# Encoder layer: gated depthwise convolution, dilated-window attention, output projection

A Trainium2 kernel in Tile, and a series of changes to it. Each change is traced through the code, then its result is given.

The kernel runs 18 weight groups of 32 k-tiles: 14 input-projection groups (conv, agv, qk, gate) and four `out` groups. Weight pairs are loaded into tag `raw`, split by ScalarE and VectorE into high and low parts, and multiplied on TensorE into four `acc` banks, which `evacuate` empties into `c4` tiles. Convolution, layer norm, attention heads and gating are Python generators, of which `pump()` writes a few steps after each k-tile under DVE and ACT budgets. The three dilation patterns are folded into one softmax by a bias that holds the log of the pattern count. Semaphores come from the framework's tracking of tile accesses, and a tile's slot is reused after all its accesses.

## The reference

~~~python
import math
import jax, jax.numpy as jnp
from jax import lax
import numpy as np
D_MODEL = 4096
BATCH = 1
SEQ = 256
DEPTH = 1
MIX_WIDTH = D_MODEL
CONV_WIDTH_CH = MIX_WIDTH // 2
ATTN_HEADS = 16
HEAD_DIM = 128
ATTN_WIDTH = ATTN_HEADS * HEAD_DIM
CONV_KERNEL = 31
DILATED_PATTERNS = ((128, 1), (512, 4), (2048, 16))
ATTN_BLOCK = 128
REL_BUCKETS = 32
REL_MAX_DISTANCE = 1024
NORM_EPS = 1e-6
LN_EPS = 1e-5
NEG_INF = -1e30
IN_SPLITS = (CONV_WIDTH_CH, CONV_WIDTH_CH, CONV_WIDTH_CH,
             ATTN_WIDTH, ATTN_WIDTH, ATTN_WIDTH, ATTN_WIDTH)
IN_WIDTH = sum(IN_SPLITS)
kernel_name = "hybrid_conformer_conv_dilated_window_attn_encoder"
def rms_norm(x, g, eps=NORM_EPS):
    xf = x.astype(jnp.float32)
    y = xf * lax.rsqrt(jnp.mean(xf * xf, axis=-1, keepdims=True) + eps) * g.astype(jnp.float32)
    return y.astype(x.dtype)
def t5_relative_bucket(rel):
    half = REL_BUCKETS // 2
    exact = half // 2
    n = jnp.abs(rel)
    nf = jnp.maximum(n, 1).astype(jnp.float32)
    large = exact + (jnp.log(nf / exact) / math.log(REL_MAX_DISTANCE / exact)
                     * (half - exact)).astype(jnp.int32)
    large = jnp.minimum(large, half - 1)
    return jnp.where(rel > 0, half, 0) + jnp.where(n < exact, n, large)
def dilated_window_attention(q, k, v, rel_bias, dilation, radius):
    B, S, H, Dh = q.shape
    L = S // dilation
    N = B * dilation
    def to_sub(t):
        return t.reshape(B, L, dilation, H, Dh).transpose(0, 2, 1, 3, 4).reshape(N, L, H, Dh)
    qs, ks, vs = to_sub(q), to_sub(k), to_sub(v)
    bq = min(ATTN_BLOCK, L)
    nb = -(-L // bq)
    Lp = nb * bq
    bk = bq + 2 * radius
    qs = jnp.pad(qs, ((0, 0), (0, Lp - L), (0, 0), (0, 0))).reshape(N, nb, bq, H, Dh)
    kpad = ((0, 0), (radius, radius + Lp - L), (0, 0), (0, 0))
    key_idx = (jnp.arange(nb) * bq)[:, None] + jnp.arange(bk)[None, :]
    kb = jnp.pad(ks, kpad)[:, key_idx]
    vb = jnp.pad(vs, kpad)[:, key_idx]
    rel = jnp.arange(bk)[None, :] - radius - jnp.arange(bq)[:, None]
    bias = rel_bias[t5_relative_bucket(rel * dilation)]
    bias = bias.transpose(2, 0, 1).astype(jnp.float32)
    key_pos = key_idx - radius
    valid = (jnp.abs(rel) <= radius)[None] & ((key_pos >= 0) & (key_pos < L))[:, None, :]
    s = jnp.einsum('nbqhd,nbkhd->nbhqk', qs.astype(jnp.float32), kb.astype(jnp.float32))
    s = s * (Dh ** -0.5) + bias
    s = jnp.where(valid[None, :, None], s, NEG_INF)
    lse = jax.nn.logsumexp(s, axis=-1)
    p = jnp.exp(s - lse[..., None])
    o = jnp.einsum('nbhqk,nbkhd->nbqhd', p, vb.astype(jnp.float32))
    o = o.reshape(N, Lp, H, Dh)[:, :L]
    lse = lse.transpose(0, 1, 3, 2).reshape(N, Lp, H)[:, :L]
    o = o.reshape(B, dilation, L, H, Dh).transpose(0, 2, 1, 3, 4).reshape(B, S, H, Dh)
    lse = lse.reshape(B, dilation, L, H).transpose(0, 2, 1, 3).reshape(B, S, H)
    return o, lse
def longnet_mixture(q, k, v, rel_bias):
    outs, lses = [], []
    for window, dilation in DILATED_PATTERNS:
        o, l = dilated_window_attention(q, k, v, rel_bias, dilation, window // (2 * dilation))
        outs.append(o)
        lses.append(l)
    w = jax.nn.softmax(jnp.stack(lses, axis=0), axis=0)
    return jnp.sum(w[..., None] * jnp.stack(outs, axis=0), axis=0)
def conformer_conv(u, glu_gate, w_dw, b_dw, ln_g, ln_b):
    a = u * jax.nn.sigmoid(glu_gate)
    c = lax.conv_general_dilated(
        a, w_dw[:, None, :].astype(a.dtype), window_strides=(1,),
        padding=[(CONV_KERNEL // 2, CONV_KERNEL // 2)],
        dimension_numbers=('NWC', 'WIO', 'NWC'), feature_group_count=a.shape[-1]) + b_dw
    cf = c.astype(jnp.float32)
    mu = jnp.mean(cf, axis=-1, keepdims=True)
    var = jnp.mean(jnp.square(cf - mu), axis=-1, keepdims=True)
    cn = (cf - mu) * lax.rsqrt(var + LN_EPS) * ln_g.astype(jnp.float32) + ln_b.astype(jnp.float32)
    return jax.nn.silu(cn).astype(u.dtype)
def setup_inputs(seed: int = 0) -> dict:
    key = jax.random.key(seed)
    ks = jax.random.split(key, 12)
    f32 = jnp.float32
    x = jax.random.normal(ks[0], (BATCH, SEQ, D_MODEL), f32)
    norm_g = 1.0 + 0.02 * jax.random.normal(ks[1], (DEPTH, D_MODEL), f32)
    w_in = jax.random.normal(ks[2], (DEPTH, D_MODEL, IN_WIDTH), f32) * D_MODEL ** -0.5
    q_norm_g = 1.0 + 0.02 * jax.random.normal(ks[3], (DEPTH, HEAD_DIM), f32)
    k_norm_g = 1.0 + 0.02 * jax.random.normal(ks[4], (DEPTH, HEAD_DIM), f32)
    rel_bias = 0.5 * jax.random.normal(ks[5], (REL_BUCKETS, ATTN_HEADS), f32)
    conv_w = jax.random.normal(ks[6], (DEPTH, CONV_KERNEL, CONV_WIDTH_CH), f32) * CONV_KERNEL ** -0.5
    conv_b = 0.02 * jax.random.normal(ks[7], (DEPTH, CONV_WIDTH_CH), f32)
    conv_ln_g = 1.0 + 0.02 * jax.random.normal(ks[8], (DEPTH, CONV_WIDTH_CH), f32)
    conv_ln_b = 0.02 * jax.random.normal(ks[9], (DEPTH, CONV_WIDTH_CH), f32)
    w_out = jax.random.normal(ks[10], (DEPTH, MIX_WIDTH, D_MODEL), f32) * MIX_WIDTH ** -0.5
    return {"x": x, "norm_g": norm_g, "w_in": w_in, "q_norm_g": q_norm_g, "k_norm_g": k_norm_g,
            "rel_bias": rel_bias, "conv_w": conv_w, "conv_b": conv_b, "conv_ln_g": conv_ln_g,
            "conv_ln_b": conv_ln_b, "w_out": w_out}
def reference(x, norm_g, w_in, q_norm_g, k_norm_g, rel_bias, conv_w, conv_b, conv_ln_g,
              conv_ln_b, w_out):
    B, S, _ = x.shape
    split_pts = list(np.cumsum(IN_SPLITS)[:-1])
    for l in range(DEPTH):
        xn = rms_norm(x, norm_g[l])
        h = jnp.einsum('bsd,de->bse', xn, w_in[l])
        c_val, c_glu, c_gate, q, k, v, a_gate = jnp.split(h, split_pts, axis=-1)
        conv_out = conformer_conv(c_val, c_glu, conv_w[l], conv_b[l], conv_ln_g[l], conv_ln_b[l])
        conv_out = conv_out * jax.nn.silu(c_gate)
        q = rms_norm(q.reshape(B, S, ATTN_HEADS, HEAD_DIM), q_norm_g[l])
        k = rms_norm(k.reshape(B, S, ATTN_HEADS, HEAD_DIM), k_norm_g[l])
        v = v.reshape(B, S, ATTN_HEADS, HEAD_DIM)
        attn = longnet_mixture(q, k, v, rel_bias).astype(x.dtype).reshape(B, S, ATTN_WIDTH)
        attn_out = attn * jax.nn.silu(a_gate)
        mixed = jnp.concatenate([conv_out, attn_out], axis=-1)
        x = x + jnp.einsum('bse,ed->bsd', mixed, w_out[l])
    return x
_drawn_inputs = setup_inputs
def setup_inputs(seed=0):
    import zlib
    import numpy as np
    out = dict(_drawn_inputs(seed))
    spreads = {}
    factors = {'norm_g': 7.086,
     'q_norm_g': 8.0,
     'k_norm_g': 8.0,
     'conv_b': 5.978,
     'conv_ln_g': 8.0,
     'conv_ln_b': 8.0}
    for name, (base, spread) in spreads.items():
        noise = np.random.default_rng([zlib.crc32(name.encode()), seed]).standard_normal(out[name].shape)
        drawn = base * np.exp(spread * noise) if base else spread * noise
        out[name] = __import__('jax').numpy.asarray(drawn.astype(out[name].dtype))
    for name, factor in factors.items():
        out[name] = (out[name] * factor).astype(out[name].dtype)
    return out
~~~

## The kernel

This version passes the check below.

~~~python
import math
from collections import deque
from contextlib import ExitStack
import numpy as np
import concourse.bass as bass
import concourse.tile as tile
from concourse import mybir
from concourse.masks import make_identity
from concourse._compat import with_exitstack
F32 = mybir.dt.float32
F32R = mybir.dt.float32r
AF = mybir.ActivationFunctionType
ALU = mybir.AluOpType
AX = mybir.AxisListType
P = 128
S = 256
D = 4096
KT = D // P
NH = 16
DH = 128
CW = 2048
TAPS = 31
MID = TAPS // 2
NORM_EPS = 1e-6
LN_EPS = 1e-5
SCALE = DH ** -0.5
NEG = -1e30
RB = 32
NDEL = 2 * S
DVE_STEP, ACT_STEP = 950, 1400
AHEAD = 3
SQUARES = {(c, 2 + s): [(c, s)] for c in range(1, 7) for s in range(2)}
SQUARES |= {(1, s): [(0, s)] for s in range(2)} | {(7, s): [(7, s)] for s in range(2)}
EVAC_TABLE = {"conv": AF.Sigmoid, "agv": AF.Silu, "gate": AF.Silu}
C_VAL, C_GLU, C_GATE, C_Q, C_K, C_V, C_AG = (2048 * i for i in range(7))
def _bias_index():
    out = np.zeros((RB + 1, NDEL), np.float32)
    half, exact, dmax = RB // 2, RB // 4, 1024
    for m in range(NDEL):
        d = m - (S - 1)
        n = abs(d)
        if n < exact:
            b = n
        else:
            b = exact + int(
                np.float32(np.log(np.float32(n) / np.float32(exact)))
                / np.float32(math.log(dmax / exact))
                * np.float32(half - exact)
            )
            b = min(b, half - 1)
        b += half if d > 0 else 0
        out[b, m] = 1.0
        c = int(n <= 64) + int(n % 4 == 0 and n <= 256) + int(n % 16 == 0 and n <= 1024)
        out[RB, m] = math.log(c) if c else NEG
    return out
class Lane:
    def __init__(self, width):
        self.gens = deque()
        self.width = width
    def add(self, gen):
        self.gens.append(gen)
    def step(self, left):
        spent = 0
        for gen in list(self.gens)[: self.width]:
            if min(left) <= 0:
                break
            try:
                cost = next(gen) or 0
            except StopIteration:
                self.gens.remove(gen)
                continue
            cost = cost if isinstance(cost, tuple) else (cost, 0)
            for i in range(2):
                left[i] -= cost[i]
            spent += sum(cost)
        return spent
@with_exitstack
def layer_kernel(
    ctx: ExitStack,
    tc: tile.TileContext,
    x,
    norm_g,
    w_in,
    q_norm_g,
    k_norm_g,
    rel_bias,
    conv_w,
    conv_b,
    conv_ln_g,
    conv_ln_b,
    w_out,
    bias_index,
    out,
):
    nc = tc.nc
    xs = x[0].rearrange("(s p) d -> p s d", p=P)
    w_in, w_out = w_in[0], w_out[0]
    const = ctx.enter_context(tc.tile_pool(name="const", bufs=1))
    sb = ctx.enter_context(tc.tile_pool(name="sb", bufs=1))
    ps = ctx.enter_context(tc.tile_pool(name="ps", bufs=1, space=bass.MemoryType.PSUM))
    def t4(name):
        return sb.tile([P, 4, 256], F32, tag="c4", bufs=15, name=name)
    def t2(name):
        return sb.tile([P, 512], F32, tag="t2", bufs=6, name=name)
    def h2(name):
        return t2(name).rearrange("p (a b) -> p a b", a=2)
    def side(name):
        return ps.tile([P, 512], F32, tag="side", bufs=4, name=name)
    ident = const.tile([P, P], F32, name="ident")
    make_identity(nc, ident)
    ones = const.tile([P, P], F32, name="ones")
    nc.vector.memset(ones, 1.0 / CW)
    def transpose(dst, src):
        n = src.shape[0]
        nc.tensor.transpose(dst, src, ident[:n, :n])
    def rsqrt(src, shape, mul, eps, name):
        n = int(np.prod(shape[1:]))
        tag = "rs_small" if n <= 32 else "rs_big"
        v = sb.tile(shape, F32, tag=tag, bufs=6, name=name + "v")
        r = sb.tile(shape, F32, tag=tag, bufs=6, name=name + "r")
        t = sb.tile(shape, F32, tag=tag, bufs=6, name=name + "t")
        cost = 60 + n
        nc.vector.tensor_scalar(v, src, mul, eps, op0=ALU.mult, op1=ALU.add)
        yield cost
        nc.scalar.activation(r, v, AF.Sqrt)
        yield
        nc.vector.reciprocal(r, r)
        nc.vector.tensor_mul(t, r, r)
        yield 3 * cost
        nc.vector.tensor_mul(t, t, v)
        nc.vector.tensor_scalar(t, t, -0.5, 1.5, op0=ALU.mult, op1=ALU.add)
        nc.vector.tensor_mul(r, r, t)
        yield 3 * cost
        return r
    warm = const.tile([P, 1], F32, name="warm")
    nc.scalar.copy(warm, ones[:, 0:1])
    g_rows = const.tile([KT, P], F32, name="g_rows")
    nc.scalar.dma_start(g_rows, norm_g[0].rearrange("(r p) -> r p", p=P))
    g_cols = const.tile([P, KT], F32, name="g_cols")
    vec_cols = const.tile([P, P], F32, name="vec_cols")
    layout = {}
    def col(nm, i=0):
        return vec_cols[:, layout[nm] + i : layout[nm] + i + 1]
    n_pairs = KT // 2
    groups = []
    for cb in range(4):
        groups.append(("conv", cb, w_in, C_GLU + 512 * cb, C_VAL + 512 * cb))
    for hg in range(4):
        groups.append(("agv", hg, w_in, C_AG + 512 * hg, C_V + 512 * hg))
        groups.append(("qk", hg, w_in, C_Q + 512 * hg, C_K + 512 * hg))
    for gp in range(2):
        groups.append(("gate", gp, w_in, C_GATE + 1024 * gp, C_GATE + 1024 * gp + 512))
    n_in = len(groups)
    for og in range(4):
        groups.append(("out", og, w_out, 1024 * og, 1024 * og + 512))
    NG = len(groups)
    raw_tiles = {}
    def load_pair(j, pieces=1):
        g, jj = divmod(j, n_pairs)
        if g >= NG:
            return
        kind, idx, w, c0, c1 = groups[g]
        if kind == "out":
            jj = (jj + n_pairs // 2) % n_pairs
        rt = sb.tile([P, 2, 2, 512], F32, tag="raw", bufs=3, name=f"raw{j}")
        raw_tiles[j] = rt
        step = 2 // pieces
        for k in range(0, 2, step):
            for e, c in enumerate((c0, c1)):
                r = 256 * jj + P * k
                nc.sync.dma_start(
                    rt[:, k : k + step, e, :],
                    w[r : r + P * step, c : c + 512].rearrange("(k p) e -> p k e", p=P),
                )
            yield
    w_split = {}
    def split_w(n):
        if n >= NG * KT:
            return
        j, kk = divmod(n, 2)
        src = raw_tiles[j][:, kk].rearrange("p e c -> p (e c)")
        wh = sb.tile([P, 1024], F32R, tag="wh", bufs=AHEAD + 1, name=f"wh{n}")
        wl = sb.tile([P, 1024], F32R, tag="wl", bufs=AHEAD + 1, name=f"wl{n}")
        nc.scalar.copy(wh, src)
        nc.vector.tensor_sub(wl, src, wh.bitcast(F32))
        w_split[n] = (wh, wl)
        if kk == 1:
            del raw_tiles[j]
            list(load_pair(j + 3))
    xh, xl = {}, {}
    def new_split(k, nm):
        h = sb.tile([P, S], F32R, tag="xh", bufs=KT, name=f"{nm}h{k}")
        l = sb.tile([P, S], F32R, tag="xl", bufs=KT, name=f"{nm}l{k}")
        return h, l
    ss = const.tile([P, 2, 8], F32, name="ss")
    x_chunks = {}
    def load_x(c, lo=0, hi=512):
        if lo == 0:
            t = t4(f"x{c}").rearrange("p a b -> p (a b)")
            x_chunks[c] = t.rearrange("p (s d) -> p s d", s=2)
        nc.sync.dma_start(x_chunks[c][:, :, lo:hi], xs[:, :, 512 * c + lo : 512 * c + hi])
    def split_x(k):
        c, kk = divmod(k, 4)
        xc = x_chunks[c]
        pt = side(f"xT{k}")
        for s in range(2):
            transpose(pt[:, P * s : P * s + P], xc[:, s, P * kk : P * kk + P])
        h, l = new_split(k, "x")
        nc.scalar.activation(h, pt[:, :S], AF.Copy, scale=g_cols[:, k : k + 1])
        nc.vector.scalar_tensor_tensor(
            l, pt[:, :S], g_cols[:, k : k + 1], h.bitcast(F32), op0=ALU.mult, op1=ALU.subtract
        )
        xh[k], xl[k] = h, l
        if (c, kk) in SQUARES:
            for c2, s in SQUARES[(c, kk)]:
                junk = t2(f"junk{c2}_{s}")
                nc.scalar.activation(
                    junk, x_chunks[c2][:, s, :], AF.Square, accum_out=ss[:, s, c2 : c2 + 1]
                )
        if kk == 3 and c + 3 < 8:
            load_x(c + 3)
    state = {}
    def finish_rstd():
        tot = const.tile([P, 2], F32, name="sstot")
        nc.vector.reduce_sum(tot, ss, axis=AX.X)
        r = yield from rsqrt(tot, [P, 2], 1.0 / D, NORM_EPS, "rx")
        keep = const.tile([P, 2], F32, name="rstd")
        nc.vector.tensor_copy(keep, r)
        state["rstd"] = [keep[:, s : s + 1] for s in range(2)]
    gqk = const.tile([P, 1], F32, name="gqk")
    wT = const.tile([P, 16, 32], F32, name="wT")
    bias_dram = tc.dram_tile([NH, NDEL], F32, name="bias_dram")
    def setup_gen():
        for _ in range(8):
            yield
        rows = const.tile([P, P], F32, name="rows")
        nc.gpsimd.memset(rows, 0.0)
        r0 = 0
        for nm, src in (
            ("conv_b", conv_b),
            ("ln_g", conv_ln_g),
            ("ln_b", conv_ln_b),
            ("q_g", q_norm_g),
            ("k_g", k_norm_g),
        ):
            n = src.shape[1] // P
            nc.gpsimd.dma_start(rows[r0 : r0 + n, :], src[0].rearrange("(r p) -> r p", p=P))
            layout[nm] = r0
            r0 += n
        cwa = t4("cwa").rearrange("p a b -> p (a b)")
        cwb = t4("cwb").rearrange("p a b -> p (a b)")
        for hh, t in enumerate((cwa, cwb)):
            nc.gpsimd.memset(t, 0.0)
            nc.gpsimd.dma_start(t[0:TAPS, :], conv_w[0][:, 1024 * hh : 1024 * hh + 1024])
        for _ in range(4):
            yield
        pv = side("pvec")
        transpose(pv[:, :P], rows)
        yield
        nc.vector.tensor_copy(vec_cols, pv[:, :P])
        nc.vector.tensor_mul(gqk, col("q_g"), col("k_g"))
        yield
        pw = side("pw")
        for t in range(16):
            src = (cwa if t < 8 else cwb)[0:32, P * (t % 8) : P * (t % 8) + P]
            transpose(pw[:, 32 * t : 32 * t + 32], src)
            if t % 8 == 7:
                yield
        nc.scalar.copy(wT.rearrange("p a b -> p (a b)"), pw)
        yield
        rb = const.tile([RB + 1, NH], F32, name="rb")
        nc.gpsimd.memset(rb, 1.0)
        nc.gpsimd.dma_start(rb[0:RB, :], rel_bias)
        oh = t2("oh")
        nc.gpsimd.dma_start(oh[0 : RB + 1, :], bias_index)
        for _ in range(4):
            yield
        pb = side("pb")
        nc.tensor.matmul(pb[0:NH, :], rb, oh[0 : RB + 1, :], start=True, stop=True)
        yield
        tb = t2("tb")
        nc.scalar.copy(tb[0:NH, :], pb[0:NH, :])
        nc.gpsimd.dma_start(bias_dram, tb[0:NH, :])
        yield
    aT, cT, mixA = {}, {}, {}
    conv_ready = {}
    def backwards(ap):
        *lead, (step, n) = ap.ap
        return bass.AP(
            tensor=ap.tensor, offset=ap.offset + (n - 1) * step, ap=[*lead, [-step, n]]
        )
    def turn(tile_, name, flip=False):
        tmp = t4(name)
        src = tile_.rearrange("p a b -> p (a b)")
        flat = tmp.rearrange("p a b -> p (a b)")
        for s in range(2):
            nc.vector.transpose(flat[:, 512 * s : 512 * s + 512], src[:, 512 * s : 512 * s + 512])
            yield 620
        blocks = flat.rearrange("p (s t b x) -> p s t b x", s=2, t=4, b=4)
        dst = src.rearrange("p (t s a x) -> p s t a x", t=4, s=2, a=4)
        for b in range(4):
            for a in range(4):
                v = blocks[32 * a : 32 * a + 32, :, :, b, :]
                to = 3 - a if flip else a
                nc.scalar.copy(
                    dst[32 * b : 32 * b + 32, :, :, to, :], backwards(v) if flip else v
                )
                if a % 2 == 1:
                    yield 0, 620
    def glu_post(cb, a):
        yield
        yield from turn(a, f"turn_a{cb}")
        aT[cb] = a
        conv_ready[cb] = True
    def conv_gen(cb):
        while cb not in conv_ready:
            yield
        a = aT[cb]
        c = cT[cb] = t4(f"cT{cb}")
        for tp in range(0, 4, 2):
            for t in (tp, tp + 1):
                ch = 4 * cb + t
                nc.vector.tensor_scalar(
                    c[:, t, :], a[:, t, :], wT[:, ch, MID : MID + 1], col("conv_b", ch),
                    op0=ALU.mult, op1=ALU.add,
                )
                yield 335
            for k in range(TAPS):
                sh = k - MID
                if sh == 0:
                    continue
                lo, hi = max(0, -sh), min(S, S - sh)
                for t in (tp, tp + 1):
                    ch = 4 * cb + t
                    nc.vector.scalar_tensor_tensor(
                        c[:, t, lo:hi], a[:, t, lo + sh : hi + sh], wT[:, ch, k : k + 1],
                        c[:, t, lo:hi], op0=ALU.mult, op1=ALU.add,
                    )
                    yield 335
    def bcast4(ap):
        return bass.AP(tensor=ap.tensor, offset=ap.offset, ap=[ap.ap[0], [0, 4], [1, S]])
    def channel_mean(srcs, name):
        tot = sb.tile([P, S], F32, tag="rs_big", bufs=6, name=name + "tot")
        for i, make in enumerate(srcs):
            v = make()
            if i:
                part = sb.tile([P, S], F32, tag="rs_big", bufs=6, name=f"{name}p{i}")
            else:
                part = tot
            nc.vector.reduce_sum(part, v.rearrange("p t s -> p s t"), axis=AX.X)
            yield 1135
            if i:
                nc.vector.tensor_add(tot, tot, part)
                yield 335
        yield
        yield
        pm = side(name + "pm")
        nc.tensor.matmul(pm[:, :S], ones, tot, start=True, stop=True)
        yield
        return pm
    conv_done = {}
    def ln_gen():
        pm = yield from channel_mean([lambda cb=cb: cT[cb] for cb in range(4)], "mu")
        mu = sb.tile([P, S], F32, tag="rs_big", bufs=6, name="mu")
        nc.scalar.copy(mu, pm[:, :S])
        yield
        for cb in range(4):
            nc.vector.tensor_sub(cT[cb], cT[cb], bcast4(mu))
            yield 1135
        def square(cb):
            sq = t4(f"sq{cb}")
            nc.scalar.activation(sq, cT[cb], AF.Square)
            return sq
        pv = yield from channel_mean([lambda cb=cb: square(cb) for cb in range(4)], "va")
        r = yield from rsqrt(pv[:, :S], [P, S], 1.0, LN_EPS, "rc")
        for cb in range(4):
            nc.vector.tensor_mul(cT[cb], cT[cb], bcast4(r))
            yield 1135
        for cb in range(4):
            for t in range(4):
                ch = 4 * cb + t
                nc.scalar.activation(
                    cT[cb][:, t, :], cT[cb][:, t, :], AF.Silu,
                    bias=col("ln_b", ch), scale=col("ln_g", ch),
                )
                if t % 2 == 1:
                    yield 900
            conv_done[cb] = True
    mix_ready = {}
    def gate_post(cb, g):
        yield
        yield from turn(g, f"turn_g{cb}")
        while cb not in conv_done:
            yield
        for t in range(4):
            nc.vector.tensor_mul(cT[cb][:, t, :], cT[cb][:, t, :], g[:, t, :])
            mix_ready[NH + 4 * cb + t] = cT[cb][:, t, :]
            yield 335
    def ag_post(hg, ag):
        yield
        yield from turn(ag, f"turn_ag{hg}")
        mixA[hg] = ag
    vt, qt, kt = {}, {}, {}
    qk_ready = {}
    def qk_norm(hg):
        st = sb.tile([P, 16], F32, tag="rs_small", bufs=6, name=f"ssqk{hg}")
        both = (qt[hg], kt[hg])
        for i, src in enumerate(both):
            sq = t4(f"sq{hg}_{i}")
            nc.scalar.activation(sq, src, AF.Square)
            yield 0, 1000
            yield
            for s in range(2):
                o = 8 * i + 4 * s
                v = sq.rearrange("p a b -> p (a b)")[:, 512 * s : 512 * s + 512]
                nc.vector.reduce_sum(
                    st[:, o : o + 4], v.rearrange("p (h d) -> p h d", h=4), axis=AX.X
                )
                yield 600
        r = yield from rsqrt(st, [P, 16], 1.0 / DH, NORM_EPS, f"rqk{hg}")
        for i, src in enumerate(both):
            for s in range(2):
                v = src.rearrange("p a b -> p (a b)")[:, 512 * s : 512 * s + 512]
                v = v.rearrange("p (h d) -> p h d", h=4)
                a = r[:, 8 * i + 4 * s : 8 * i + 4 * s + 4]
                rb = bass.AP(tensor=a.tensor, offset=a.offset, ap=[a.ap[0], [1, 4], [0, DH]])
                nc.vector.tensor_mul(v, v, rb)
                yield 600
        yield from turn(qt[hg], f"turn_q{hg}", flip=True)
        yield from turn(kt[hg], f"turn_k{hg}")
        yield
        nc.vector.tensor_scalar_mul(kt[hg], kt[hg], gqk)
        yield 650
        qk_ready[hg] = True
    def head_gen(hg, hh):
        h = 4 * hg + hh
        hs = slice(DH * hh, DH * hh + DH)
        while hg not in qk_ready:
            yield
        T = sb.tile([P, 384], F32, tag="toep", bufs=2, name=f"T{h}")
        nc.gpsimd.dma_start(
            T,
            bass.AP(
                tensor=bias_dram.tensor,
                offset=bias_dram.offset + h * NDEL,
                ap=[[1, P], [1, 384]],
            ),
        )
        psc = side(f"psc{h}").rearrange("p (i j) -> p i j", i=2)
        for it in range(2):
            nc.tensor.matmul(
                psc[:, it, :], qt[hg][:, hh, P * it : P * it + P], kt[hg][:, hh, :],
                start=True, stop=True,
            )
        yield
        pr = t2(f"pr{h}")
        pi = pr.rearrange("p (i j) -> p i j", i=2)
        window = bass.AP(tensor=T.tensor, offset=T.offset + P, ap=[T.ap[0], [-P, 2], [1, 256]])
        nc.vector.scalar_tensor_tensor(pi, psc, SCALE, window, op0=ALU.mult, op1=ALU.add)
        nm = sb.tile([P, 2], F32, tag="st", bufs=8, name=f"nm{h}")
        z = sb.tile([P, 2], F32, tag="st", bufs=8, name=f"z{h}")
        nc.vector.reduce_max(nm, pi, axis=AX.X, negate=True)
        yield 1200
        for it in range(2):
            nc.scalar.activation(
                pi[:, it, :], pi[:, it, :], AF.Exp,
                bias=nm[:, it : it + 1], accum_out=z[:, it : it + 1],
            )
        yield 0, 700
        nc.vector.reciprocal(z, z)
        for it in range(2):
            nc.vector.tensor_scalar_mul(pi[:, it, :], pi[:, it, :], z[:, it : it + 1])
        yield 600
        tmp = t2(f"turn_p{h}")
        nc.vector.transpose(tmp, pr)
        yield 620
        blocks = tmp.rearrange("p (i j b x) -> p j i b x", i=2, j=2, b=4)
        dst = pr.rearrange("p (j i a x) -> p j i a x", j=2, i=2, a=4)
        for b in range(4):
            for a in range(4):
                nc.scalar.copy(
                    dst[32 * b : 32 * b + 32, :, :, 3 - a, :],
                    backwards(blocks[32 * a : 32 * a + 32, :, :, b, :]),
                )
            yield 0, 800
        yield
        pT = pr.rearrange("p (j i) -> p j i", j=2)
        po = side(f"po{h}")
        for jt in range(2):
            nc.tensor.matmul(
                po[:, :S], vt[hg][:, jt, hs], pT[:, jt, :], start=jt == 0, stop=jt == 1
            )
        yield
        m = mixA[hg][:, hh, :]
        nc.vector.tensor_mul(m, m, po[:, :S])
        mix_ready[h] = m
        yield 400
    mh, ml = {}, {}
    progress = {"in": -1}
    def mix_split_gen():
        for kk in range(KT):
            while not (kk in mix_ready and progress["in"] >= kk + 2):
                yield
            h, l = new_split(kk, "m")
            src = mix_ready[kk]
            nc.scalar.copy(h, src)
            nc.vector.tensor_sub(l, src, h.bitcast(F32))
            mh[kk], ml[kk] = h, l
            yield 335
    fg, mix_lane, conv_lane = Lane(3), Lane(1), Lane(1)
    fg.add(setup_gen())
    for cb in range(4):
        conv_lane.add(conv_gen(cb))
    conv_lane.add(ln_gen())
    mix_lane.add(mix_split_gen())
    left = [0, 0]
    def pump():
        for i, quota in enumerate((DVE_STEP, ACT_STEP)):
            left[i] = min(left[i] + quota, quota)
        mix_lane.step(left)
        fg.step(left)
        for _ in range(8):
            if not conv_lane.step(left):
                break
    xr_tiles = {}
    def evacuate(g, e, accs):
        kind, idx = groups[g][:2]
        rstd = state.get("rstd")
        if kind == "out":
            for s in range(2):
                t = xr_tiles[(g, e)][:, s, :]
                nc.vector.tensor_add(t, t, accs[s])
                c = groups[g][3 + e]
                eng = nc.sync if g == NG - 1 else nc.gpsimd
                eng.dma_start(out[0][P * s : P * s + P, c : c + 512], t)
            return
        if kind == "conv" and e == 1:
            pair = state["sig"]
        else:
            tile_ = t4(f"{kind}{idx}_{e}")
            pair = tile_.rearrange("p a b -> p (a b)").rearrange("p (s c) -> p s c", s=2)
        for s in range(2):
            t = pair[:, s, :]
            if kind == "conv" and e == 0:
                nc.scalar.activation(t, accs[s], AF.Sigmoid, scale=rstd[s])
                state["sig"], state["sig_tile"] = pair, tile_
            elif kind == "conv":
                nc.vector.scalar_tensor_tensor(t, accs[s], rstd[s], t, op0=ALU.mult, op1=ALU.mult)
            elif kind == "gate" or (kind == "agv" and e == 0):
                nc.scalar.activation(t, accs[s], AF.Silu, scale=rstd[s])
            elif s == 0:
                nc.vector.tensor_scalar_mul(t, accs[s], rstd[s])
            else:
                nc.scalar.activation(t, accs[s], AF.Copy, scale=rstd[s])
        if kind == "conv" and e == 1:
            fg.add(glu_post(idx, state["sig_tile"]))
        elif kind == "gate":
            fg.add(gate_post(2 * idx + e, tile_))
        elif kind == "agv" and e == 0:
            fg.add(ag_post(idx, tile_))
        elif kind == "agv":
            vt[idx] = pair
        elif kind == "qk" and e == 0:
            qt[idx] = tile_
        elif kind == "qk":
            kt[idx] = tile_
            fg.add(qk_norm(idx))
            for hh in range(4):
                fg.add(head_gen(idx, hh))
    accs = {}
    def products(n, e, part):
        g, k = divmod(n, KT)
        if k == 0 and part == 0:
            accs[(g, e)] = [
                ps.tile([P, 512], F32, tag="acc", bufs=4, name=f"acc{g}_{e}_{s}") for s in range(2)
            ]
        if g < n_in:
            h, l = xh[k], xl[k]
        else:
            while k not in mh:
                pump()
            h, l = mh[k], ml[k]
        w = w_split[n][part][:, 512 * e : 512 * e + 512]
        for s in range(2):
            a = accs[(g, e)][s]
            hs, ls = h[:, P * s : P * s + P], l[:, P * s : P * s + P]
            if part == 0:
                nc.tensor.matmul(a, hs, w, start=k == 0, stop=False)
                nc.tensor.matmul(a, ls, w, start=False, stop=False)
            else:
                nc.tensor.matmul(a, hs, w, start=False, stop=k == KT - 1)
        if part == 1:
            if k == KT - 1:
                evacuate(g, e, accs.pop((g, e)))
            if e == 1:
                del w_split[n]
    load_x(0, 0, P)
    first = load_pair(0, pieces=2)
    next(first)
    load_x(0, P, 2 * P)
    list(first)
    load_x(0, 2 * P, 512)
    second = load_pair(1, pieces=2)
    next(second)
    load_x(1, 0, P)
    list(second)
    load_x(1, P, 512)
    list(load_pair(2))
    load_x(2)
    spin = side("spin")
    def spin_up(n):
        for _ in range(n):
            nc.tensor.matmul(spin[:, :P], ones, ones, start=True, stop=True)
    spin_up(5)
    pg = side("pg")
    transpose(pg[:, :KT], g_rows)
    nc.vector.tensor_copy(g_cols, pg[:, :KT])
    split_x(0)
    split_w(0)
    spin_up(4)
    split_x(1)
    for n in range(NG * KT):
        g, k = divmod(n, KT)
        if g == n_in - 1:
            progress["in"] = k
        elif g >= n_in:
            progress["in"] = KT + 2
        if groups[g][0] == "out" and k in (8, 12):
            e = (k - 8) // 4
            c = groups[g][3 + e]
            t = t4(f"xr{g}_{e}").rearrange("p a b -> p (a b)").rearrange("p (s c) -> p s c", s=2)
            nc.gpsimd.dma_start(t, xs[:, :, c : c + 512])
            xr_tiles[(g, e)] = t
        products(n, 0, 0)
        if n == 0:
            split_w(1)
            products(n, 0, 1)
            split_x(2)
            split_w(2)
            split_x(3)
            split_w(3)
            rstd_steps = finish_rstd()
        else:
            if k == KT - 1:
                products(n, 0, 1)
            if k > 0:
                products(n - 1, 1, 0)
                products(n - 1, 1, 1)
            if n + 3 < KT and n > 1:
                split_x(n + 3)
            split_w(n + AHEAD)
            if k < KT - 1:
                products(n, 0, 1)
            else:
                products(n, 1, 0)
                products(n, 1, 1)
            if n == 1:
                split_x(n + 3)
        if k == KT - 3 and groups[g][0] in EVAC_TABLE:
            nc.scalar.activation(warm, ones[:, 0:1], EVAC_TABLE[groups[g][0]])
        if 26 <= n <= 28:
            next(rstd_steps)
        elif n == 29:
            list(rstd_steps)
        pump()
_BIAS_INDEX = _bias_index()
_INS = [
    "x", "norm_g", "w_in", "q_norm_g", "k_norm_g", "rel_bias", "conv_w", "conv_b",
    "conv_ln_g", "conv_ln_b", "w_out",
]
_OUT = ((1, S, D), "float32")
def kernel(**inputs):
    import concourse.bacc as _bacc
    from concourse.bass_utils import run_bass_kernel_spmd as _run
    nc = _bacc.Bacc("TRN2", target_bir_lowering=False, num_devices=1)
    arrays, args = {}, []
    feed = {name: inputs[name] for name in _INS}
    feed["bias_index"] = _BIAS_INDEX
    for name, a in feed.items():
        a = np.ascontiguousarray(a)
        arrays[f"in_{name}_dram"] = a
        args.append(
            nc.dram_tensor(
                f"in_{name}_dram", a.shape, mybir.dt.from_np(a.dtype), kind="ExternalInput"
            ).ap()
        )
    args.append(
        nc.dram_tensor(
            "out_dram", _OUT[0], mybir.dt.from_np(np.dtype(_OUT[1])), kind="ExternalOutput"
        ).ap()
    )
    with tile.TileContext(nc) as tc, tc.manual_schedule():
        layer_kernel(tc, *args)
    r = _run(nc, [arrays], core_ids=[0])
    return r.results[0]["out_dram"]
~~~

## The check

Each version is built for the chip and then run in the instruction-level simulator with its race detector on. The run must end, and the outputs must be finite and agree with the reference within bounds. A version can fail by a data race (a PSUM bank conflict among them), a semaphore race, a deadlock, NaN or inf, wrong values, a read of memory that it has not written, or a refusal by the build. The simulator fills memory that was never written with NaN and refuses most reads of bytes that still belong to an earlier tile. Tile gives a tile its slot at its first write; tiles of one tag take their slots in the order in which the code first writes them, while other ready work may be reordered; a deadlock over slots is found when the kernel is built.

## Change 1, to the kernel above

~~~diff
--- before.py
+++ after.py
@@ -29,6 +29,7 @@
 NDEL = 2 * S
 DVE_STEP, ACT_STEP = 950, 1400
 AHEAD = 3
+RAW = 3
 SQUARES = {(c, 2 + s): [(c, s)] for c in range(1, 7) for s in range(2)}
 SQUARES |= {(1, s): [(0, s)] for s in range(2)} | {(7, s): [(7, s)] for s in range(2)}
 EVAC_TABLE = {"conv": AF.Sigmoid, "agv": AF.Silu, "gate": AF.Silu}
@@ -244,14 +245,14 @@
             ("k_g", k_norm_g),
         ):
             n = src.shape[1] // P
-            nc.gpsimd.dma_start(rows[r0 : r0 + n, :], src[0].rearrange("(r p) -> r p", p=P))
+            nc.sync.dma_start(rows[r0 : r0 + n, :], src[0].rearrange("(r p) -> r p", p=P))
             layout[nm] = r0
             r0 += n
         cwa = t4("cwa").rearrange("p a b -> p (a b)")
         cwb = t4("cwb").rearrange("p a b -> p (a b)")
         for hh, t in enumerate((cwa, cwb)):
             nc.gpsimd.memset(t, 0.0)
-            nc.gpsimd.dma_start(t[0:TAPS, :], conv_w[0][:, 1024 * hh : 1024 * hh + 1024])
+            nc.sync.dma_start(t[0:TAPS, :], conv_w[0][:, 1024 * hh : 1024 * hh + 1024])
         for _ in range(4):
             yield
         pv = side("pvec")
@@ -270,9 +271,9 @@
         yield
         rb = const.tile([RB + 1, NH], F32, name="rb")
         nc.gpsimd.memset(rb, 1.0)
-        nc.gpsimd.dma_start(rb[0:RB, :], rel_bias)
+        nc.sync.dma_start(rb[0:RB, :], rel_bias)
         oh = t2("oh")
-        nc.gpsimd.dma_start(oh[0 : RB + 1, :], bias_index)
+        nc.sync.dma_start(oh[0 : RB + 1, :], bias_index)
         for _ in range(4):
             yield
         pb = side("pb")
@@ -280,7 +281,7 @@
         yield
         tb = t2("tb")
         nc.scalar.copy(tb[0:NH, :], pb[0:NH, :])
-        nc.gpsimd.dma_start(bias_dram, tb[0:NH, :])
+        nc.sync.dma_start(bias_dram, tb[0:NH, :])
         yield
     aT, cT, mixA = {}, {}, {}
     conv_ready = {}
@@ -438,7 +439,7 @@
         while hg not in qk_ready:
             yield
         T = sb.tile([P, 384], F32, tag="toep", bufs=2, name=f"T{h}")
-        nc.gpsimd.dma_start(
+        nc.sync.dma_start(
             T,
             bass.AP(
                 tensor=bias_dram.tensor,
@@ -531,8 +532,7 @@
                 t = xr_tiles[(g, e)][:, s, :]
                 nc.vector.tensor_add(t, t, accs[s])
                 c = groups[g][3 + e]
-                eng = nc.sync if g == NG - 1 else nc.gpsimd
-                eng.dma_start(out[0][P * s : P * s + P, c : c + 512], t)
+                nc.sync.dma_start(out[0][P * s : P * s + P, c : c + 512], t)
             return
         if kind == "conv" and e == 1:
             pair = state["sig"]
~~~

This change moves the setup loads, the `bias_dram` write, the `toep` loads and the output stores of all `out` groups but the last, whose stores are there already, from `nc.gpsimd` to `nc.sync`, and adds an unused constant `RAW`. Two things are to be checked: whether no transfer on the `nc.sync` queue waits for work that needs a weight load queued behind it, and whether each `T` load reads `bias_dram` only after its write has landed.

`load_pair(j + 3)` is written directly after the last reader of pair j, so a weight load waits only for earlier work. The setup targets `rows`, `cwa`, `cwb` and `rb` are first written by `nc.gpsimd.memset`; at n = 8 tag `c4` holds at most six x chunks, `cwa` and `cwb`, 8 of 15. `oh` follows `junk` tiles that nobody reads. Tag `toep` has two slots, and `Lane.step` steps heads in order, so head h−2 has written the `scalar_tensor_tensor` that reads its T before T of head h is loaded. An output store follows its `tensor_add`, which needs products up to n = 32g + 31, whose weights are queued ahead. No transfer waits on a load behind it.

The `bias_dram` write is step 23 of `setup_gen`, at n = 22; the first `qk` group ends at n = 191. Each T load reads through `bias_dram.tensor`, inside row h (127 + 383 = 510 of 512), so the framework makes it wait for the write's completion semaphore. The Trainium skill's page "DMA: Bandwidth & Descriptors" says that this semaphore, not a shared queue, gives the order.

Verdict: it passes the check.

Result: the version passed the check.

## Change 2, to the kernel above

~~~diff
--- before.py
+++ after.py
@@ -99,7 +99,7 @@
     sb = ctx.enter_context(tc.tile_pool(name="sb", bufs=1))
     ps = ctx.enter_context(tc.tile_pool(name="ps", bufs=1, space=bass.MemoryType.PSUM))
     def t4(name):
-        return sb.tile([P, 4, 256], F32, tag="c4", bufs=15, name=name)
+        return sb.tile([P, 4, 256], F32, tag="c4", bufs=13, name=name)
     def t2(name):
         return sb.tile([P, 512], F32, tag="t2", bufs=6, name=name)
     def h2(name):
~~~

This change lowers the slots of tag `c4`, from which `t4` draws, from 15 to 13. Two things are to be checked: whether every `c4` tile's first write can get a slot from tiles whose remaining readers do not depend on that write, and whether the `xr` loads waiting for a `c4` slot on `nc.gpsimd` hold back no `T` load needed to free one.

`evacuate(12, 0)` and `evacuate(12, 1)` both run at n = 415 with no `pump()` between them, and each first writes a gate tile by a ScalarE `activation`. The tiles `agv0_0` to `agv3_0` and `cT0` to `cT3` await `mix_split_gen`, idle while `progress["in"]` is −1, until n = 416: eight slots. `qk_norm(3)`, added at n = 383, takes one step per pump. Its step 27, at n = 409, first writes `turn_k3`; by n = 415 four of the eight copy steps are still to come. `qk_ready[3]` is unset, so the heads keep `agv3_1`, `qk3_0` and `qk3_1`: twelve slots. `gate0_0` takes the thirteenth.

`gate0_1` needs a fourteenth. `tc.manual_schedule()` keeps each engine's written order, and the Trainium skill (page "PSUM — Partial Sum Buffer") calls ScalarE's queue strict FIFO. The copies that finish `turn_k3`, turn `gate0_0` and split the mix all stand behind this `activation`, which waits for a slot that only they can free.

The `xr` loads are written from n = 456, beyond this point, and play no part. The circle over `c4` is closed: deadlock.

Verdict: it deadlocks.

Result: the version deadlocked.

~~~text
DeadlockException: Deadlock detected!
Tile T14_9596 (needed by I-9597, InstDMACopy from kernel.py::441) is waiting for a slot of tag 'toep' of pool 'sb' (bufs=2); all of that tag's slots are held by T12_9408, T13_9413.
Tile gate0_1_9277 (needed by I-9278, InstActivation from kernel.py::550) is waiting for a slot of tag 'c4' of pool 'sb' (bufs=13); all of that tag's slots are held by agv0_0_3685, agv1_0_5050, agv2_0_6493, agv3_0_7888, agv3_1_7907, cT0_1241, cT1_2200, cT2_3200, cT3_4164, gate0_0_9258, qk3_0_8632, qk3_1_8651, turn_k3_9151.
Tile raw212_9292 (needed by I-9293, InstDMACopy from kernel.py::171) is waiting for a slot of tag 'raw' of pool 'sb' (bufs=3); all of that tag's slots are held by raw209_9167, raw210_9205, raw211_9245.
[cut]
~~~

## Change 3, on top of change 1

~~~diff
--- before.py
+++ after.py
@@ -580,7 +580,8 @@
             while k not in mh:
                 pump()
             h, l = mh[k], ml[k]
-        w = w_split[n][part][:, 512 * e : 512 * e + 512]
+        at = 512 if groups[g][3 + e] > groups[g][4 - e] else 0
+        w = w_split[n][part][:, at : at + 512]
         for s in range(2):
             a = accs[(g, e)][s]
             hs, ls = h[:, P * s : P * s + P], l[:, P * s : P * s + P]
@@ -629,7 +630,7 @@
             e = (k - 8) // 4
             c = groups[g][3 + e]
             t = t4(f"xr{g}_{e}").rearrange("p a b -> p (a b)").rearrange("p (s c) -> p s c", s=2)
-            nc.gpsimd.dma_start(t, xs[:, :, c : c + 512])
+            nc.sync.dma_start(t, xs[:, :, c : c + 512])
             xr_tiles[(g, e)] = t
         products(n, 0, 0)
         if n == 0:
~~~

This change makes `products` choose the half of `w_split` by comparing the group's two column offsets, and moves the `xr` loads from `nc.gpsimd` to `nc.sync`. Two things are to be checked: whether an `xr` load waiting for a `c4` slot holds back no weight load needed to free it, and whether the half chosen for each `e` is the one where `load_pair` placed that column block.

`xr14_0` and `xr14_1` are loaded at n = 456 and 460. `qk_ready[3]` is set at n = 421; heads 12 to 15 and sixteen head splits then charge 4 × 2820 + 16 × 335 = 16640 DVE units against 35 × 950 before n = 456, so `mixA`, `vt[3]`, `qt[3]` and `kt[3]` are past their last access. Tag `c4` keeps at most four `cT`, four gate and three `turn_g` tiles, 11; both `xr` tiles make 13 of 15. From n = 488 only `xr` tiles remain, since n = 479 needed `mh[31]`. No `xr` load waits on a weight load behind it.

`load_pair` writes `rt[:, k : k + step, e, :]` from `(c0, c1)`, so half 0 always holds `c0`. `at` instead gives 512 to the larger offset. In `qk`, `gate` and `out` groups `c0` is the smaller and both agree. In `conv` groups `c0` is 2048 + 512cb against 512cb, and in `agv` groups 12288 + 512hg against 10240 + 512hg. There each `e` reads the other block: the kernel forms sigmoid(value) times glu, gates with silu(v) and attends over the gate. Both mixed halves come out finite and wrong.

Verdict: it gives wrong values.

Result: the version gave wrong values.

~~~text
output 0 (1, 256, 4096): relative error 1.268e+00 (under 2e-2 is asked for); farthest at (0, 3, 1583): -109.60830688476562 for 98.5256118774414
~~~

## Change 4, on top of change 1

~~~diff
--- before.py
+++ after.py
@@ -29,7 +29,7 @@
 NDEL = 2 * S
 DVE_STEP, ACT_STEP = 950, 1400
 AHEAD = 3
-RAW = 3
+RAW = 4
 SQUARES = {(c, 2 + s): [(c, s)] for c in range(1, 7) for s in range(2)}
 SQUARES |= {(1, s): [(0, s)] for s in range(2)} | {(7, s): [(7, s)] for s in range(2)}
 EVAC_TABLE = {"conv": AF.Sigmoid, "agv": AF.Silu, "gate": AF.Silu}
@@ -100,7 +100,7 @@
     sb = ctx.enter_context(tc.tile_pool(name="sb", bufs=1))
     ps = ctx.enter_context(tc.tile_pool(name="ps", bufs=1, space=bass.MemoryType.PSUM))
     def t4(name):
-        return sb.tile([P, 4, 256], F32, tag="c4", bufs=15, name=name)
+        return sb.tile([P, 4, 256], F32, tag="c4", bufs=13, name=name)
     def t2(name):
         return sb.tile([P, 512], F32, tag="t2", bufs=6, name=name)
     def h2(name):
@@ -163,7 +163,7 @@
         kind, idx, w, c0, c1 = groups[g]
         if kind == "out":
             jj = (jj + n_pairs // 2) % n_pairs
-        rt = sb.tile([P, 2, 2, 512], F32, tag="raw", bufs=3, name=f"raw{j}")
+        rt = sb.tile([P, 2, 2, 512], F32, tag="raw", bufs=RAW, name=f"raw{j}")
         raw_tiles[j] = rt
         step = 2 // pieces
         for k in range(0, 2, step):
@@ -187,7 +187,7 @@
         w_split[n] = (wh, wl)
         if kk == 1:
             del raw_tiles[j]
-            list(load_pair(j + 3))
+            list(load_pair(j + RAW))
     xh, xl = {}, {}
     def new_split(k, nm):
         h = sb.tile([P, S], F32R, tag="xh", bufs=KT, name=f"{nm}h{k}")
@@ -607,6 +607,7 @@
     load_x(1, P, 512)
     list(load_pair(2))
     load_x(2)
+    list(load_pair(3))
     spin = side("spin")
     def spin_up(n):
         for _ in range(n):
@@ -629,7 +630,7 @@
             e = (k - 8) // 4
             c = groups[g][3 + e]
             t = t4(f"xr{g}_{e}").rearrange("p a b -> p (a b)").rearrange("p (s c) -> p s c", s=2)
-            nc.gpsimd.dma_start(t, xs[:, :, c : c + 512])
+            nc.sync.dma_start(t, xs[:, :, c : c + 512])
             xr_tiles[(g, e)] = t
         products(n, 0, 0)
         if n == 0:
~~~

This change gives tag `raw` four slots with a matching prefetch distance and a fourth prologue load, cuts tag `c4` to 13 slots, and moves the `xr` loads to `nc.sync`. Two things are to be checked: whether every weight pair is loaded once before `split_w` reads it, and whether every `c4` first write, including `xr` on `nc.sync`, gets a slot without waiting on work behind it.

The prologue loads pairs 0 to 3 into four `raw` slots. `split_w(2j+1)` is the last reader of pair j and then calls `load_pair(j + RAW)`, so pairs 4 and up are each loaded once, four pairs before their use, into a slot whose last read is already written. The weight side holds.

For tag `c4`, n = 415 is the tight place: `evacuate(12, 0)` and `evacuate(12, 1)` follow each other there with no `pump()` between. Accesses still to come keep four `mixA` tiles and four `cT` tiles (`mix_split_gen` needs `progress["in"]` of at least 2, and it is −1), the tiles `agv3_1`, `qk3_0` and `qk3_1` for heads waiting on `qk_ready[3]`, and `turn_k3`. `qk_norm(3)` has taken 32 steps since n = 383, and `turn_k3` spans steps 27 to 36. That is 12; `gate0_0` makes 13.

`gate0_1` is first written by a ScalarE `activation`. Every copy that would free a slot, those of `turn_k3` first, is written later on ScalarE, which `tc.manual_schedule()` keeps in order. The `activation` waits for a slot and its slot waits for ScalarE: deadlock, well before the `xr` loads at n = 456.

Verdict: it deadlocks.

Result: the version deadlocked.

~~~text
DeadlockException: Deadlock detected!
Tile gate0_1_9280 (needed by I-9281, InstActivation from kernel.py::550) is waiting for a slot of tag 'c4' of pool 'sb' (bufs=13); all of that tag's slots are held by agv0_0_3688, agv1_0_5053, agv2_0_6496, agv3_0_7891, agv3_1_7910, cT0_1244, cT1_2203, cT2_3203, cT3_4167, gate0_0_9261, qk3_0_8635, qk3_1_8654, turn_k3_9154.
Tile raw213_9295 (needed by I-9296, InstDMACopy from kernel.py::172) is waiting for a slot of tag 'raw' of pool 'sb' (bufs=4); all of that tag's slots are held by raw209_9131, raw210_9170, raw211_9208, raw212_9248.
Tile acc13_1_0_9306 (needed by I-9308, InstMatmult from kernel.py::588) is waiting for a slot of tag 'acc' of pool 'ps' (bufs=4); all of that tag's slots are held by acc12_1_0_8681, acc12_1_1_8682, acc13_0_0_9285, acc13_0_1_9286.
[cut]
~~~

## Change 5, on top of change 1

~~~diff
--- before.py
+++ after.py
@@ -163,23 +163,28 @@
         kind, idx, w, c0, c1 = groups[g]
         if kind == "out":
             jj = (jj + n_pairs // 2) % n_pairs
-        rt = sb.tile([P, 2, 2, 512], F32, tag="raw", bufs=3, name=f"raw{j}")
+        lo, gap, pitch = min(c0, c1), abs(c1 - c0), w.shape[1]
+        rt = sb.tile([P, 2, 1024], F32, tag="raw", bufs=RAW, name=f"raw{j}")
         raw_tiles[j] = rt
-        step = 2 // pieces
-        for k in range(0, 2, step):
-            for e, c in enumerate((c0, c1)):
-                r = 256 * jj + P * k
-                nc.sync.dma_start(
-                    rt[:, k : k + step, e, :],
-                    w[r : r + P * step, c : c + 512].rearrange("(k p) e -> p k e", p=P),
-                )
+        rows = w[256 * jj : 256 * jj + 256].rearrange("(k p) e -> p k e", p=P)
+        if gap == 512 and pieces == 1:
+            nc.sync.dma_start(rt, rows[:, :, lo : lo + 1024])
+            yield
+            return
+        for k in range(2):
+            src = bass.AP(
+                tensor=w.tensor,
+                offset=w.offset + (256 * jj + P * k) * pitch + lo,
+                ap=[[pitch, P], [gap, 2], [1, 512]],
+            )
+            nc.sync.dma_start(rt[:, k].rearrange("p (e c) -> p e c", e=2), src)
             yield
     w_split = {}
     def split_w(n):
         if n >= NG * KT:
             return
         j, kk = divmod(n, 2)
-        src = raw_tiles[j][:, kk].rearrange("p e c -> p (e c)")
+        src = raw_tiles[j][:, kk]
         wh = sb.tile([P, 1024], F32R, tag="wh", bufs=AHEAD + 1, name=f"wh{n}")
         wl = sb.tile([P, 1024], F32R, tag="wl", bufs=AHEAD + 1, name=f"wl{n}")
         nc.scalar.copy(wh, src)
@@ -187,7 +192,7 @@
         w_split[n] = (wh, wl)
         if kk == 1:
             del raw_tiles[j]
-            list(load_pair(j + 3))
+            list(load_pair(j + RAW))
     xh, xl = {}, {}
     def new_split(k, nm):
         h = sb.tile([P, S], F32R, tag="xh", bufs=KT, name=f"{nm}h{k}")
@@ -580,7 +585,8 @@
             while k not in mh:
                 pump()
             h, l = mh[k], ml[k]
-        w = w_split[n][part][:, 512 * e : 512 * e + 512]
+        at = 512 if groups[g][3 + e] > groups[g][4 - e] else 0
+        w = w_split[n][part][:, at : at + 512]
         for s in range(2):
             a = accs[(g, e)][s]
             hs, ls = h[:, P * s : P * s + P], l[:, P * s : P * s + P]
@@ -629,7 +635,7 @@
             e = (k - 8) // 4
             c = groups[g][3 + e]
             t = t4(f"xr{g}_{e}").rearrange("p a b -> p (a b)").rearrange("p (s c) -> p s c", s=2)
-            nc.gpsimd.dma_start(t, xs[:, :, c : c + 512])
+            nc.sync.dma_start(t, xs[:, :, c : c + 512])
             xr_tiles[(g, e)] = t
         products(n, 0, 0)
         if n == 0:
~~~

This change stores both column blocks of a `raw` tile in ascending column order using fewer transfers, selects the half in `products` by column offset, and moves the `xr` loads to `nc.sync`. Two things are to be checked: whether the hand-built `bass.AP` in `load_pair` addresses the intended rows and columns of `w`, and whether `at` selects the column block belonging to `e` in every group.

`w` is the 2-D weight matrix, `pitch` is 14336 for `w_in` and 4096 for `w_out`, and `lo` is the smaller column. The `bass.AP` starts at row 256·jj + 128·k, column `lo`, and steps `[pitch, P]`, `[gap, 2]`, `[1, 512]`: partition p gets row p of the k-tile, with columns `lo` + 512 values, then `lo + gap` + 512 values. `gap` is 2048 in `conv`, `agv` and `qk`. The farthest element is row 4095, column 11776 + 2048 + 511 = 14335, the last one. `gate` and `out` have `gap == 512` and take one 1024-column run of the same rows. Half 0 of a `raw` tile is thus always the lower block.

`at` is 512 exactly when the column of `e` exceeds the other one. In `conv` (2048 + 512cb over 512cb) and `agv` (12288 + 512hg over 10240 + 512hg), `e` = 0 reads half 512; in `qk`, `gate` and `out` it reads half 0. Each matches the layout.

The `xr` loads on `nc.sync` start at n = 456, when heads 12 to 15 and their splits are written and `c4` keeps at most four `cT`, four gate and three `turn_g` tiles; with both `xr14` tiles 13 of 15 are used.

Verdict: it passes the check.

Result: the version passed the check.

## Change 6, to the kernel above

~~~diff
--- before.py
+++ after.py
@@ -531,8 +531,7 @@
                 t = xr_tiles[(g, e)][:, s, :]
                 nc.vector.tensor_add(t, t, accs[s])
                 c = groups[g][3 + e]
-                eng = nc.sync if g == NG - 1 else nc.gpsimd
-                eng.dma_start(out[0][P * s : P * s + P, c : c + 512], t)
+                nc.sync.dma_start(out[0][P * s : P * s + P, c : c + 512], t)
             return
         if kind == "conv" and e == 1:
             pair = state["sig"]
~~~

This change issues the output stores of all four `out` groups on `nc.sync`, where only the last group's were before. Two things are to be checked: whether a store waiting for its `tensor_add` holds back no weight load on `nc.sync` that this add depends on, and whether a stored `xr` tile's `c4` slot is reused only after the store has read it.

An `out` group g is evacuated at n = 32g + 31, 479 for the first. There the `tensor_add` reads `accs` after the products of n = 479, whose weights are pair 239. `split_w` runs three k-tiles ahead and loads three pairs ahead: `split_w(481)`, written at n = 478, already queued pair 243. The next weight load, pair 244, is written at n = 480 and serves n = 488. The last weight split on VectorE in front of the add is `split_w(481)` or `split_w(482)`, which read pairs 240 and 241. A store waiting on `nc.sync` therefore delays pair 244 and later ones, on which its add does not depend.

Each `xr` tile has one load, two `tensor_add` writes in place and two stores. The slot is released only after all accessors, the stores' completion included, so the queue that issues them does not matter. Demand is small as well: n = 479 needs `mh[31]`, so every `cT`, gate and `turn_g` access is already written, and only the eight `xr` tiles draw on 15 `c4` slots afterwards. No slot is rewritten under a store.

Verdict: it passes the check.

Result: the version passed the check.

## Change 7, to the kernel above

~~~diff
--- before.py
+++ after.py
@@ -607,6 +607,7 @@
     load_x(1, P, 512)
     list(load_pair(2))
     load_x(2)
+    list(load_pair(3))
     spin = side("spin")
     def spin_up(n):
         for _ in range(n):
@@ -629,7 +630,7 @@
             e = (k - 8) // 4
             c = groups[g][3 + e]
             t = t4(f"xr{g}_{e}").rearrange("p a b -> p (a b)").rearrange("p (s c) -> p s c", s=2)
-            nc.gpsimd.dma_start(t, xs[:, :, c : c + 512])
+            nc.sync.dma_start(t, xs[:, :, c : c + 512])
             xr_tiles[(g, e)] = t
         products(n, 0, 0)
         if n == 0:
~~~

This change adds a `load_pair(3)` call to the prologue and moves the `xr` loads from `nc.gpsimd` to `nc.sync`. Two things are to be checked: whether an `xr` load waiting for a `c4` slot holds back no weight load needed to free it, and whether the three `raw` slots serve every load, including both of pair 3, without a wait on work queued behind it.

The first `xr` loads are written at n = 456 and 460. Heads 12 to 15 are runnable from the pump of n = 421; they and the sixteen head splits charge 16640 DVE units, and 35 pumps of 950 precede n = 456. What can still be accessed in tag `c4` is four `cT`, four gate tiles and at most three `turn_g` tiles, 11 of 15; two `xr` tiles make 13. Any slot beyond these belongs to a tile whose last access is earlier, fed by pairs up to 231, all queued ahead. From n = 488 only `xr` tiles use the tag. No weight load behind an `xr` load is needed to free its slot.

Pairs 0, 1 and 2 fill the three `raw` slots. The prologue's pair 3 waits for pair 0's last reader, `split_w(1)`, which needs, of `nc.sync`, only transfers in front of it: x chunk 0 and pair 0 are queued earlier. `split_w(1)` then calls `load_pair(j + 3)` and loads pair 3 again into a new tile. The first copy has no reader, so its slot is free once its own two transfers land. `raw_tiles[3]` names the second copy, which `split_w(6)` and `split_w(7)` read. Both hold the same weights.

Verdict: it passes the check.

Result: the version passed the check.

## Change 8, on top of change 5

~~~diff
--- before.py
+++ after.py
@@ -250,7 +250,7 @@
             ("k_g", k_norm_g),
         ):
             n = src.shape[1] // P
-            nc.sync.dma_start(rows[r0 : r0 + n, :], src[0].rearrange("(r p) -> r p", p=P))
+            nc.gpsimd.dma_start(rows[r0 : r0 + n, :], src[0].rearrange("(r p) -> r p", p=P))
             layout[nm] = r0
             r0 += n
         cwa = t4("cwa").rearrange("p a b -> p (a b)")
~~~

This change moves the five loads into `rows` from `nc.sync` to `nc.gpsimd`, leaving the other setup loads on `nc.sync`. Two things are to be checked: whether each load into `rows` is ordered after the `nc.gpsimd.memset` of `rows`, and whether the transpose into `pvec` that fills `vec_cols` reads `rows` only after all five loads have landed.

`nc.gpsimd.memset(rows, 0.0)` writes all 128 partitions of `rows`, and the five loads overwrite rows 0–15, 16–31, 32–47, 48 and 49, which are disjoint. The Trainium skill's page "GPSIMD Engine Reference" says that an instruction's completion gates only what waits on its semaphore and does not hold back the next Pool instruction, so sharing `nc.gpsimd` does not put the loads after the memset's writes. The order comes from the tracked overlap: each load writes bytes that the memset wrote, and the framework makes it wait for the memset's semaphore. The loads need no order among themselves. Rows 50 to 127 keep the zeros.

`transpose(pv[:, :P], rows)` reads the whole of `rows`, so it overlaps the memset and all five loads and waits for the completion of each. The four `yield` steps between them are not what orders it. `nc.vector.tensor_copy(vec_cols, pv[:, :P])` follows the transpose, and `col` takes its offsets from `layout`, filled in the same loop as the loads. `cwa`, `cwb`, `rb` and `oh` keep their own loads on `nc.sync`, each before its reader. `vec_cols` holds the five vectors complete.

Verdict: it passes the check.

Result: the version passed the check.
